# A change to a kernel

A Trainium2 kernel in Tile. Each change is traced through the code before it is run; then its result is given, and at the end why.

## The inputs

From the reference program:

~~~python
D_MODEL = 2048
BATCH = 1
SEQ = 256
DEPTH = 1
DEC_BATCH = 8
DEC_SEQ = 4
PAST_LEN = 2048
PAGE_SIZE = 128
LRU_WIDTH = D_MODEL // 2
LRU_BLOCKS = 8
LRU_BS = LRU_WIDTH // LRU_BLOCKS
LRU_C = 8.0
CONV_W = 4
GLA_HEADS = 4
GLA_DK = D_MODEL // 4 // GLA_HEADS
GLA_DV = D_MODEL // 2 // GLA_HEADS
GLA_RANK = 16
GLA_TAU = 16.0
GLA_CHUNK = 64
MLSTM_HEADS = 4
MLSTM_WIDTH = D_MODEL // 2
MLSTM_DH = MLSTM_WIDTH // MLSTM_HEADS
MLSTM_QKV_BS = 4
MLSTM_NB = MLSTM_WIDTH // MLSTM_QKV_BS
MLSTM_CHUNK = 64
D_FF = 4 * D_MODEL
N_BRANCH = 3
EPS = 1e-6
SPLIT_SIZES = (LRU_WIDTH, GLA_HEADS * GLA_DK, GLA_HEADS * GLA_DK, GLA_HEADS * GLA_DV, GLA_RANK,
               GLA_HEADS * GLA_DV, MLSTM_WIDTH, MLSTM_WIDTH, 2 * MLSTM_HEADS, N_BRANCH * D_MODEL)
D_IN = (LRU_WIDTH + 2 * GLA_HEADS * GLA_DK + 2 * GLA_HEADS * GLA_DV + GLA_RANK
        + 2 * MLSTM_WIDTH + 2 * MLSTM_HEADS + N_BRANCH * D_MODEL)
kernel_name = 'hybrid_rglru_gla_mlstm_decoder_step'
~~~

The reference program's inputs, by name, type and shape:

~~~text
x_prompt: float32 [1, 256, 2048]
x_sample: float32 [8, 4, 2048]
c_prompt: float32 [1, 2048]
c_sample: float32 [8, 2048]
state_lru_h: float32 [1, 8, 1024]
state_lru_conv: float32 [1, 8, 3, 1024]
state_gla: float32 [1, 8, 4, 128, 256]
state_mlstm_C: float32 [1, 8, 4, 256, 256]
state_mlstm_n: float32 [1, 8, 4, 256]
state_mlstm_m: float32 [1, 8, 4]
state_mlstm_conv: float32 [1, 8, 3, 1024]
w_ada: float32 [1, 2048, 12288]
b_ada: float32 [1, 12288]
g_norm1: float32 [1, 2048]
g_norm2: float32 [1, 2048]
w_in: float32 [1, 2048, 12312]
lru_conv_w: float32 [1, 4, 1024]
lru_conv_b: float32 [1, 1024]
lru_w_a: float32 [1, 8, 128, 128]
lru_b_a: float32 [1, 1024]
lru_w_x: float32 [1, 8, 128, 128]
lru_b_x: float32 [1, 1024]
lru_lam: float32 [1, 1024]
gla_w_g2: float32 [1, 16, 512]
gla_b_g: float32 [1, 512]
gla_g_norm: float32 [1, 256]
ml_conv_w: float32 [1, 4, 1024]
ml_conv_b: float32 [1, 1024]
ml_w_q: float32 [1, 256, 4, 4]
ml_w_k: float32 [1, 256, 4, 4]
ml_w_v: float32 [1, 256, 4, 4]
ml_b_if: float32 [1, 8]
ml_g_norm: float32 [1, 256]
w_br_lru: float32 [1, 1024, 2048]
w_br_gla: float32 [1, 1024, 2048]
w_br_ml: float32 [1, 1024, 2048]
w_out: float32 [1, 2048, 2048]
w_ff1: float32 [1, 2048, 8192]
w_ff2: float32 [1, 8192, 2048]
g_final: float32 [2048]
~~~

## The kernel

This version passes the check below. Parts that the changes do not touch are left out, as marked.

~~~python
import math
from contextlib import ExitStack, contextmanager, nullcontext
import concourse.bass as bass
import concourse.tile as tile
from concourse import mybir
from concourse._compat import with_exitstack
F32 = mybir.dt.float32
F32R = mybir.dt.float32r
AF = mybir.ActivationFunctionType
ALU = mybir.AluOpType
AX = mybir.AxisListType
P = 128
D = 2048
KT = D // P
NP = 256
NB = 8
TS = 4
NS = NB * TS
N = NP + NS
# ... lines 20 to 31 left out
def _offsets(spec):
    off, at = {}, 0
# ... lines 34 to 39 left out
B_LRU, B_Q, B_GATE, B_MX, B_MO, B_MG = 0, 2, 6, 8, 10, 12
@with_exitstack
def trunk(ctx, tc, io):
    nc = tc.nc
    PSUM = bass.MemoryType.PSUM
    V, S, G, T, Q = nc.vector, nc.scalar, nc.gpsimd, nc.tensor, nc.sync
    cp = ctx.enter_context(tc.tile_pool(name="cp", bufs=1))
    big = ctx.enter_context(tc.tile_pool(name="big", bufs=1))
    wp = ctx.enter_context(tc.tile_pool(name="wp", bufs=3))
    sp = ctx.enter_context(tc.tile_pool(name="sp", bufs=2))
    pm = ctx.enter_context(tc.tile_pool(name="pm", bufs=4, space=PSUM))
    px = ctx.enter_context(tc.tile_pool(name="px", bufs=2, space=PSUM))
    pi = ctx.enter_context(tc.tile_pool(name="pi", bufs=1, space=PSUM))
    pa = ctx.enter_context(tc.tile_pool(name="pa", bufs=1, space=PSUM))
    ring = ctx.enter_context(tc.tile_pool(name="ring", bufs=1))
# ... lines 55 to 59 left out
    def slot(i, dt=F32):
        shape = [P, 2, 8, N] if dt == F16 else [P, 8, N]
        return big.tile(shape, dt, tag=f"s{i}", name=nm(f"s{i}"))
    def flat(t):
        return t.rearrange("p a n -> p (a n)")
# ... lines 65 to 68 left out
    def sc(shape, tag, bufs=2):
# ... lines 70 to 72 left out
    first = 144
# ... lines 74 to 77 left out
    def Pm(n):
        a, w = POFF[n]
        return par[:, a:a + w]
    ident, eye = C("ident"), C("eye")
    ones = cp.tile([P, P], F32, tag="ones", name="ones")
# ... lines 83 to 95 left out
        def f(h):
            T.matmul(p[:, 0:w], ident[:, 32 * h:32 * h + 1].to_broadcast([P, P]), r[:, 0:w], start=True, stop=True)
        return f
    at = {"raw": (None,), "hi": (None,), "lo": (None,), "n": 0}
    bufs = {"raw": 3, "hi": 3, "lo": 3}
# ... lines 101 to 106 left out
            return sp.tile([P, 1028], dt, tag="st", name=nm("st"), bufs=2)[:, 0:1024]
# ... lines 108 to 110 left out
        return [weight_tile(n) for n in ("raw", "hi", "lo")]
    def stream(w, blk, act, kt, evac, g0=0, width=512, ahead=True, k0=0, kg=2, behind=None, banks=None):
        nm_t = width // P
        pss = banks or [pm.tile([P, 512], F32, tag="mm", name=nm("mm")) for _ in range(nm_t)]
        for g in range(k0 // kg, kt // kg):
            with tc.high_priority() if ahead else nullcontext():
                raw, hi, lo = (t.rearrange("p (k m) -> p k m", k=kg) for t in weight_tiles())
# ... lines 118 to 120 left out
                    pace["lo"] = V.tensor_tensor(out=lo, in0=raw, in1=hi.bitcast(F32), op=ALU.subtract)
            def part(m, kk, i):
                k = kg * g + kk
                ps, ms = pss[m][:, :N], slice(m * P, (m + 1) * P)
# ... lines 125 to 135 left out
            if behind and g == 1:
                for m in range(nm_t):
                    for kk in range(kg):
                        for i in range(2):
                            with tc.issue_after(pace["last"].ins):
                                part(m, kk, i)
            for m in range(nm_t):
                for kk in range(kg):
                    for i in range(2 if behind and g == 1 else 0, 3):
                        part(m, kk, i)
                if g == kt // kg - 1:
                    with tc.high_priority():
                        evac(m, pss[m][:, :N])
            yield
    def power_of_two(p, n, of, keep=None):
        q, t, u = (of[:, i:i + 1] for i in (4, 5, 6))
        V.tensor_reduce(out=q, in_=p[:, 0:n], axis=AX.X, op=ALU.add)
        if keep is not None:
# ... lines 154 to 158 left out
    def rows_total(of, n, p=None):
        p = misc() if p is None else p
        T.matmul(p[:, 0:n], words(ones, 1, BF16), words(of[:, 0:n], 1, BF16), start=True, stop=True)
# ... lines 162 to 164 left out
    def in_order():
        traced = nc.cur_bb.bb.instructions
        n = len(traced)
        yield
        for i in traced[n:]:
            if i.engine in queued:
                tc.add_manual_dep(i, queued[i.engine].name, mybir.DependencyInfo(mybir.DependencyClass.NoSync, mybir.DependencyReason.DATA),
                                  reason="in_order")
            if i.engine in (mybir.EngineType.PE, mybir.EngineType.Activation, mybir.EngineType.DVE):
                queued[i.engine] = i
    taken = {"n": 0, "of": 0}
    def bank():
        taken["n"] += 1
        return longp() if taken["of"] and taken["n"] % taken["of"] == 0 else pm.tile([P, 512], F32, tag="mm", name=nm("mm"))
    class Block:
        def __init__(self, w, blk, width, g0=0, by_act=(0, 2), branch=None):
            self.w, self.blk, self.g0, self.by_act, self.branch = w, blk, g0, by_act, branch
            self.nm_t, self.kg = width // P, 1024 // width
# ... lines 183 to 189 stand in the diff
        def scale(self):
            self.t, self.u = power_of_two(self.p, 4, self.of, None if self.branch is None else self.of[:, 0:1])
            if self.branch in pipe["sums"]:
                self.weigh()
        def weigh(self):
            z = pipe["sums"]["z"]
            V.scalar_tensor_tensor(z, self.of[:, 0:1], pipe["sums"][self.branch], z, ALU.mult, ALU.add)
# ... lines 197 to 203 stand in the diff
        def start(self, act, back, factor):
            if self.branch is not None:
                self.weigh()
            self.c = self.of[:, 7:8]
            V.scalar_tensor_tensor(self.c, self.t, factor, back, ALU.mult, ALU.mult)
            self.act = act
            self.ps = [bank() for _ in range(self.nm_t)]
        def multiply(self, g, hi, lo, ms, kks):
            hi, lo = (t_.rearrange("p (k m) -> p k m", k=self.kg) for t_ in (hi, lo))
            for m in ms:
                for kk in kks:
                    k = self.kg * g + kk
                    xh, xl = self.act(k)
                    for i, (a, x) in enumerate(((hi, xh), (hi, xl), (lo, xh))):
                        pace["last"] = T.matmul(self.ps[m][:, :N], a[:, kk, m * P:(m + 1) * P], x, start=k == 0 and i == 0,
                                                stop=k == 4 * self.kg - 1 and i == 2)
    pipe = {"blocks": [], "places": [], "raws": {}, "pairs": {}, "fetched": 0, "scanned": 0, "converted": 0, "totals": 0, "at": 0,
            "scan": 12, "total": 8, "now": None, "first": None, "before": {}, "after": {}, "sums": {}, "once": (), "when": {}}
    def pipe_fetch():
        while pipe["places"] and pipe["fetched"] < 4 * len(pipe["blocks"]):
            i = pipe["fetched"]
# ... lines 225 to 231 stand in the diff
            i = pipe["scanned"]
            pipe["blocks"][i // 4].scan(i % 4, pipe["raws"][i])
            pipe["scanned"] += 1
    def pipe_total(to):
        while pipe["totals"] < min(to + 1, len(pipe["blocks"])) and pipe["scanned"] >= 4 * pipe["totals"] + 4:
            pipe["blocks"][pipe["totals"]].total()
            pipe["totals"] += 1
    def pipe_convert(to):
        to = min(to, 4 * pipe["totals"] - 1, pipe["converted"] + 1)
        while pipe["converted"] <= to:
            i = pipe["converted"]
            b, g = pipe["blocks"][i // 4], i % 4
            if g == 0:
                b.scale()
            tag = ("uh", "hi", "lo")[i % 3]
            t = (wp if i % 3 else sp).tile([P, 2048], F16, tag=tag, name=nm("pair"), bufs=3)
            pipe["pairs"][i] = t[:, 0:1024], t[:, 1024:2048]
            raw = pipe["raws"].pop(i)
            b.convert(g, raw, *pipe["pairs"][i])
            if i not in pipe["once"]:
                pipe["places"].append(raw)
            pipe["converted"] += 1
            pipe_fetch()
# ... lines 255 to 261 stand in the diff
                with in_order():
                    with ahead():
                        for f in pipe["before"].pop(s, ()):
                            f()
                        if g == 0:
                            b.start(act, back() if callable(back) else back, factor)
                            pipe["now"] = b if pipe["total"] == 8 else None
                            if pre:
                                pre(b.c)
# ... lines 271 to 284 stand in the diff
                    del pipe["pairs"][s]
                    if pipe["first"]:
                        while pipe["first"] and pipe["when"].get(4 * pipe["totals"] + 3, s) <= s - 2 and 4 * pipe["totals"] - 8 <= s:
                            pipe_total(pipe["totals"])
                    elif not pipe["now"]:
                        pipe_total((s + pipe["total"]) // 4)
                    for f in pipe["after"].pop(s, ()):
# ... lines 292 to 298 stand in the diff
        for _ in gen:
            if pace["every"]:
                if pace["n"] >= 0:
                    step(pace["every"][pace["n"] % len(pace["every"])])
# ... lines 303 to 309 stand in the diff
    side = []
    def beside(g):
        side.append(g)
        return g
    def finish(g):
        while g in side:
            if next(g, side) is side:
                side.remove(g)
    ct, th9 = (t288()[:, 0:KT * 9].rearrange("p (k c) -> p k c", k=KT) for _ in range(2))
    Q.dma_start(ct, io["ct"])
    S.activation(th9, ct, AF.Tanh, scale=0.5)
    V.scalar_tensor_tensor(th9, th9, 1.0, ct, ALU.add, ALU.mult)
    silc = cp.tile([P, KT * 9 + 23], F32, tag="silc", name="silc")
    V.memset(silc[:, KT * 9:], 0.0)
    V.tensor_scalar(silc[:, 0:KT * 9].rearrange("p (k c) -> p k c", k=KT), th9, 0.5, None, ALU.mult)
    def words(a, i, dt):
        return a.bitcast(dt).rearrange("p (a two) -> p a two", two=2)[:, :, i]
    mod = cp.tile([P, 6, KT, 9], F32, tag="mod", name="mod")
    modf = mod.rearrange("p j k c -> p (j k c)")
    bada = Pm("bada").rearrange("p (j k) -> p j k", j=6)
    def by_feature(ps, h, n):
        t = t288()[:, 0:n]
        V.transpose(t, ps[:, 256 * h:256 * h + n])
        return t.rearrange("p (m c) -> p m c", c=32)
    slots = {"ids": (None,), "n": 1, "queue": Q}
    halves_of = []
    def raw_tile():
        i = slots["ids"][slots["n"] % len(slots["ids"])]
        slots["n"] += 1
        if i is None:
            return [ring.tile([P, 2048], F32, tag="ag", name=nm("ag"))]
        if i == "xh":
            halves_of.append(0)
            g = 2 * (len(halves_of) % 2)
            return [flat(big.tile([P, 4, N], F32, tag=f"xh{g + j}", name=nm("xc")))[:, 0:1024] for j in range(2)]
        if i == "st":
            return [sp.tile([P, 1028], F32, tag="st", name=nm("st"), bufs=2)[:, 0:1024] for _ in range(2)]
        if i == "uh":
            return [sp.tile([P, 2048], F16, tag="uh", name=nm("uh"), bufs=3).bitcast(F32) for _ in range(2)]
        return [flat(slot(i))[:, 0:2048]]
    def cond_product(name, load, each, cols, stat, finish, kt=KT):
        acc_ = []
        def products(raw, q):
            if not acc_:
                acc_.append(pa.tile([P, 512], F32, tag="pa", name=nm("pa")))
            ps = acc_[0]
# ... lines 356 to 379 left out
    def ada_finish(kind, n=8):
        def finish(h, pv):
# ... lines 382 to 384 left out
            if kind in (SC1, SC2):
                gg = Pm("g1" if kind == SC1 else "g2")
                V.scalar_tensor_tensor(o, o, 1.0, gg[:, r].unsqueeze(2).to_broadcast([P, n, 9]), ALU.add, ALU.mult)
        return finish
    wada = {k: io["wada"][i] for i, k in enumerate((GT1, SH2, SC2, GT2))}
    def silu_c(k):
        return silc[:, 9 * k:9 * k + 32]
    def ada(kind):
        def load(raw, k):
            if len(raw) == 2:
                for h in range(2):
                    slots["queue"].dma_start(raw[h], wada[kind][h, k])
            else:
                slots["queue"].dma_start(raw[0].rearrange("p (h m) -> p h m", h=2), wada[kind][:, k].rearrange("h p m -> p h m"))
        return cond_product(kind, load, 1, 2048, silu_c, ada_finish(kind))
    def ada_half(name, kind, h):
        def load(raw, q):
            for i, r in enumerate(raw):
                n = 2 // len(raw)
                a = 2 * q + n * i
                slots["queue"].dma_start(r.rearrange("p (k m) -> p k m", k=n), wada[kind][h, a:a + n].rearrange("k p m -> p k m"))
        return cond_product(name, load, 2, 1024, silu_c, lambda _, pv: ada_finish(kind)(h, pv))
    def ada_quarter(kind, h):
        def load(raw, q):
            n = 2048 // len(raw)
            for i, r in enumerate(raw):
                Q.dma_start(r, io["wq"][int(kind == SH1), h, q, :, n * i:n * i + n])
        return cond_product(f"{'sh' if kind == SH1 else 'sc'}{h}", load, 4, 512, silu_c, lambda _, pv: ada_finish(kind, 4)(h, pv))
    def shift_product(name, dst, base, each, step):
        nb = 2 * len(dst)
        def load(raw, q):
            for i in range(each):
                k = each * q + i
                w = io["win"][base:base + nb, k // 2, :, 512 * (k % 2):512 * (k % 2) + 512]
                Q.dma_start(raw[0][:, 512 * nb * i:512 * nb * (i + 1)].rearrange("p (b m) -> p b m", b=nb), w.rearrange("b p m -> p b m"))
        def add(d, o, last):
# ... lines 421 to 427 stand in the diff
        def end(h, pv):
            o = sc([P, 8, 9], "cor")
            V.tensor_copy(o, pv[:, :, 0:9])
            shifts.append(beside(add(dst[h], o, shifts[-1] if shifts else None)))
        return cond_product(name, load, each, 512 * nb, lambda k: modf[:, (SH1 * KT + k) * 9:(SH1 * KT + k) * 9 + 32], end, 4)
    done = set()
    held = []
    shifts = []
    def units():
        yield from ada_quarter(SC1, 0)
        for h in range(1, 4):
            yield from ada_quarter(SC1, h)
            yield from ada_quarter(SH1, h)
        yield from ada_quarter(SH1, 0)
        yield from shift_product("corb", (lx,), B_LRU, 2, 2)
        yield from shift_product("cora", (qk, vv), B_Q, 1, 1)
        yield from ada(GT1)
        for h in range(2):
            yield from ada_half(f"sj{h}", SH2, h)
        for h in range(2):
            yield from ada_half(f"sm{h}", SC2, h)
        for h in range(2):
            yield from ada_half(f"gt{h}", GT2, h)
    left = units()
    also = {}
    def load_one():
        u = next(left, None)
        if u:
            held.append((u[0], u[1](), u[2], u[3]))
    late = []
    def evaluate():
        while late:
            late.pop()()
    def visit(n=99):
        evaluate()
        for _ in range(min(n, len(held))):
            name, raw, products, end = held.pop(0)
            products(raw)
            if end:
                done.add(name)
                if name == "gt0":
                    late.append(end)
                else:
                    end()
    def step(cs):
        for c in cs:
            if c == "L":
                load_one()
            elif c == "E":
                evaluate()
            elif c in "VF":
                with tc.high_priority(), tc.issue_after(pace["last"].ins):
                    visit(4 if c == "F" else 99)
            elif c in also:
# ... lines 482 to 487 left out
            visit(len(names) - names[::-1].index(n) if n in names else 99)
    def sumsq(ps, x, k, s):
        if k == 0:
            S.activation(s, x, AF.Square)
            return
        sq = t288()
# ... lines 494 to 506 stand in the diff
        pace["sq"] = S.activation(sq, x, AF.Square)
        if 0 < k < KT - 4:
            G.tensor_tensor(out=s, in0=s, in1=sq, op=ALU.add)
        else:
            pair.append(sq)
        if k == KT - 1:
            with tc.issue_after(pace["last"].ins):
                for i, q in enumerate(pair):
                    T.matmul(ps[:, :N], ones, q, start=i == 0, stop=i == 4)
# ... lines 516 to 524 left out
    def rstd_of(ps):
        return inv_sqrt(row("lf"), ps[:, :N], bias=eps, scale=1.0 / D)
    def smp(a):
        return a[..., NP:N].rearrange("p k (b t) -> p k b t", b=NB)
    def split(dst_h, dst_l, src):
        n = src.shape[1]
        step = 2 if len(src.shape) == 3 else n
        for a in range(0, n, step):
            r = slice(a, min(a + step, n))
            S.activation(dst_h[:, r], src[:, r], AF.Copy)
# ... lines 535 to 542 left out
    xl = [big.tile([P, n, N], F32R, tag=f"xl{i}", name=nm("xl")) for i, n in enumerate((9, 7))]
# ... lines 544 to 546 left out
    ps = longp()
# ... lines 548 to 553 left out
        def f(m, p):
            S.copy(dst[:, base + m, :], p)
        return f
    slots.update(ids=(3, 4, 5, 6, 7, None, "st", "uh"), n=0)
    for u in range(4):
        load_one()
    for u in range(4):
        for k in range(2 * u, min(2 * u + 2, 4)):
            sq = t288()
# ... lines 563 to 573 left out
    def samples(x, r, kind, op, V=V):
        xs, h = x[:, :, NP:N], pair_in(xh, r.start)[:, :, NP:N]
        V.tensor_tensor(out=smp(x), in0=smp(x), in1=mod[:, kind, r, 1:9].unsqueeze(3).to_broadcast([P, 2, NB, TS]), op=op)
# ... lines 577 to 581 left out
        return V.tensor_tensor(out=low(r.start, 2)[:, :, NP:N], in0=xs, in1=h.bitcast(F32), op=ALU.subtract)
    def scale(k, order=None):
# ... lines 584 to 587 left out
        def now(e):
# ... lines 589 to 609 left out
        V.tensor_tensor(out=x[:, :, NP:N], in0=x[:, :, NP:N], in1=rs[:, NP:N].unsqueeze(1).to_broadcast([P, 2, NS]), op=ALU.mult)
# ... lines 611 to 640 left out
        V.tensor_tensor(out=smp(x), in0=smp(x), in1=sh_u[:, r, 1:9].unsqueeze(3).to_broadcast([P, 2, NB, TS]), op=ALU.add)
        V.tensor_copy(h, xs)
        V.tensor_tensor(out=x16[0][:, r, 1, NP:N], in0=xs, in1=h, op=ALU.subtract)
# ... lines 644 to 670 left out
        def f(m, p):
            d = dst[:, base + m, :]
            V.tensor_tensor(out=d, in0=d, in1=p, op=ALU.add)
# ... lines 674 to 681 left out
    def norm_part():
        for k in range(2 * len(sums) + 4, 2 * len(sums) + 6):
            sq = ssq if k == 4 else t288()
# ... lines 685 to 720 left out
    also.update(X=more_x, N=norm_part)
# ... lines 722 to 725 left out
    def conv_tile(x, y, w, b, m):
        S.activation(y[:, m, 0:NP], x[:, m, 0:NP], AF.Identity, bias=b[:, m:m + 1], scale=w[:, m, 3:4])
# ... lines 728 to 730 left out
    def conv(x, y, w, b, state, cout, scr, tiles=range(8)):
        w = w.rearrange("p (k j) -> p k j", k=8)
        f = flat(scr)
# ... lines 734 to 753 left out
            conv_tile(x, y, w, b, m)
            yield
    def lru():
        while not shifts or shifts[0] in side:
            yield
        def log_sigmoid():
            lam = Pm("lam")
# ... lines 761 to 787 stand in the diff
        for m in range(4):
            conv_tile(lx, uc, Pm("lcw").rearrange("p (k j) -> p k j", k=8), Pm("lcb"), m)
            yield
            next(rest, None)
            yield
        hb, ls2, ls4 = res
# ... lines 794 to 796 left out
        wa = flat(wax)[:, 0:1024].rearrange("p (n d) -> p n d", n=8)
        wx = flat(wax)[:, 1024:2048].rearrange("p (n d) -> p n d", n=8)
        G.dma_start(flat(wax)[:, 0:2048], io["lruw"])
        yield from conv(lx, uc, Pm("lcw"), Pm("lcb"), "lst", "o_lconv", slot(1), range(4, 8))
        thr, thi, tt = slot(5), slot(0), slot(1)
        aa = thr
        ps = {}
        for n in range(8 + 2):
            if n >= 2:
                i = n - 2
                for j, t in ((0, thr), (1, thi)):
                    S.activation(t[:, i, :], ps.pop((i, j))[:, :N], AF.Tanh, bias=hb[:, j, i:i + 1], scale=0.5)
                S.activation(tt[:, i, :], thr[:, i, :], AF.Tanh, bias=ls2[:, i:i + 1], scale=ls2[:, i:i + 1])
                S.activation(aa[:, i, :], thr[:, i, :], AF.Exp, bias=ls4[:, i:i + 1], scale=ls4[:, i:i + 1])
            if n < 8:
                for j, w in ((0, wa), (1, wx)):
                    ps[n, j] = misc()
                    T.matmul(ps[n, j][:, :N], w[:, n, :], uc[:, n, :], start=True, stop=True)
# ... lines 815 to 825 left out
        st = sc([P, 8, NB], "lh0", 1)
        V.tensor_tensor(out=st, in0=aa[:, :, NP:N:TS], in1=Pm("h0").rearrange("p (k b) -> p k b", k=8), op=ALU.mult)
        V.tensor_tensor(out=thi[:, :, NP:N:TS], in0=thi[:, :, NP:N:TS], in1=st, op=ALU.add)
# ... lines 829 to 831 left out
        for h in range(8):
            r = slice(h * N, (h + 1) * N)
            V.tensor_tensor_scan(flat(hh)[:, r], flat(aa)[:, r], flat(thi)[:, r], 0.0, ALU.mult, ALU.add)
# ... lines 835 to 837 left out
        G.tensor_copy(ho[:, :, 0:1], hh[:, :, NP - 1:NP])
        G.tensor_copy(ho[:, :, 1:9], hh[:, :, NP + 3:N:TS])
        G.dma_start(io["o_lh"], ho)
        yield from measured(ylru, hh, slot(0, F16), "lam0", 0)
    ready_ = []
    def branches():
# ... lines 844 to 850 stand in the diff
        y16 = dst
        for h in range(4):
            S.activation(pipe["junk"][:, 0:2 * N], flat(src[:, 2 * h:2 * h + 2]), AF.Square, accum_out=of[:, h:h + 1])
            if h == 1:
                yield
        yield
        p = rows_total(of, 4)
        yield
        t, u = power_of_two(p, 4, of, of[:, 0:1])
        V.tensor_scalar(of[:, 0:1], of[:, 0:1], 16.0, None, ALU.mult)
        if branch == 0:
            z.append(sc([P, 8], "lam3", 1))
            V.memset(z[0], 0.0)
            pipe["sums"]["z"] = z[0][:, 0:1]
        pipe["sums"][branch] = of[:, 0:1]
        for h in range(4):
            r = slice(2 * h, 2 * h + 2)
            S.activation(y16[:, 0, r], src[:, r], AF.Copy, scale=u)
# ... lines 869 to 877 left out
    for w, first_, n in ((io["win2"], 0, 4),):
        pipe["blocks"] += [Block(w, first_ + i, 256) for i in range(n)]
    def branch_blocks(br, w):
        gates_of = [[Block(io["win2"], 2 * (B_MG - B_GATE + 4 * br + b) + i, 256) for i in range(2)] for b in range(4)]
        outs = [Block(io[w], b, 512, branch=br) for b in range(4)]
        if br == 0:
            pipe["blocks"] += [*sum(gates_of, []), *outs]
        else:
            for g, o in zip(gates_of, outs):
                pipe["blocks"] += [*g, o]
    branch_blocks(0, "wbl")
    pipe["blocks"] += [Block(io["win2"], 2 * (B_MX - B_GATE) + i, 256) for i in range(4)]
    branch_blocks(1, "wbg")
    pipe["blocks"] += [Block(io["win2"], 2 * (B_MO - B_GATE) + i, 256) for i in range(4)]
    branch_blocks(2, "wbm")
    pipe["blocks"] += [Block(io["wout"], i, 256) for i in range(8)]
    for hb in range(9):
        if hb < 8:
            pipe["blocks"] += [Block(io["wf1"], 4 * hb + i, 256, by_act=(0,)) for i in range(4)]
        if hb:
            pipe["blocks"] += [Block(io["wf2"], i, 512, g0=4 * (hb - 1), by_act=(0, 2, 3)) for i in range(4)]
    xlw, wsum = [], []
    wn_of = sc([P, 8], "sums", 6)
    def pipe_begin():
        assert len(last16) == 1
        xlw.append(big.tile([P, 9 * N], F32, tag="xl0", name=nm("xw")))
        pipe["junk"] = xlw[0][:, 2048:2560].bitcast(BF16)
        once = [sp.tile([P, 2048], F16, tag="uh", name=nm("uh"), bufs=3).bitcast(F32) for _ in range(2)]
        pipe["once"] = (2, 3)
        pipe["places"] += [xlw[0][:, 0:1024], xlw[0][:, 1024:2048], *once]
        with in_order(), ahead():
            pipe_fetch()
# ... lines 910 to 916 stand in the diff
            S.activation(pipe["junk"][:, 0:512], wn_[:, 0:512], AF.Square, accum_out=wn_of[:, 0:1])
            rows_total(wn_of, 1, p[:, 400:401])
            pipe_convert(0)
    blocks = [(B_Q, qk, 0), (B_Q + 1, qk, 4), (B_Q + 2, vv, 0), (B_Q + 3, vv, 4), (B_LRU, lx, 0), (B_LRU + 1, lx, 4)]
    every(". X X X NL NL NNL NNLF LL L LF L L L LF L L L LF L L L L FL L L L . FL L L L . FL L ZL FL L L . V" + 8 * " .")
    also.update(Z=lambda: slots.update(ids=(5, 6, None, 7), n=0))
    beside(finals())
    halves_ = beside(halves16())
    for q in range(4):
        for i, (b, dst, base) in enumerate(blocks if q < 3 else blocks[4:] + blocks[:4]):
# ... lines 927 to 931 left out
            banks = [misc(), misc()] + [pm.tile([P, 512], F32, tag="mm", name=nm("mm")) for _ in range(2)] if i % 2 else None
# ... lines 933 to 935 left out
            if q == 3 and i == 1:
                lru_ = beside(branches())
                wn_ = sp.tile([P, 1028], F32, tag="st", name=nm("st"), bufs=2)
                Q.dma_start(wn_[:, 0:512], io["wsm"])
    drain("cora")
    visit()
    every("")
    slots.update(queue=G)
    hselr = cp.tile([P, 4], F32R, tag="hselr", name="hselr")
    with tc.issue_after(pace["hi"].ins):
        S.activation(hselr, C("hsel"), AF.Copy)
# ... lines 947 to 953 stand in the diff
        pipe_fetch()
        pipe_convert(3)
        pipe_convert(3)
        pipe_scan(7)
    def narrow_parts():
        wt, wu = power_of_two(wsum[0][:, 400:401], 1, wn_of)
        V.tensor_tensor(out=wn_of[:, 7:8], in0=wt, in1=back1(), op=ALU.mult)
        S.activation(wnh, wn_[:, 0:512], AF.Copy, scale=wu)
        V.scalar_tensor_tensor(wnl, wn_[:, 0:512], wu, wnh, ALU.mult, ALU.subtract)
    sm = cp.tile([P, N], F32, tag="sm", name="sm")
    def narrow():
        p = wsum[0]
        for i in range(4):
            for n, (a, b) in enumerate(((wnh, 0), (wnh, 1), (wnl, 0))):
                for j in range(4):
                    k = 4 * i + j
                    T.matmul(p[32 * j:32 * j + 32, :N], a[:, 32 * k:32 * k + 32], act_x(k)[b], start=i == 0 and n == 0, stop=i == 3 and n == 2)
        S.activation(sm, p[:, :N], AF.Copy, scale=wn_of[:, 7:8])
    sg = slot(2)
    def gate_silu(m, p, c):
        z, th = t288(), t288()
# ... lines 975 to 982 stand in the diff
    def softlog(dst, p, bias, tmp):
        S.activation(tmp, p, AF.Abs, bias=bias)
        V.tensor_scalar(dst, p, bias, 0.0, ALU.add, ALU.min)
    def by_sequence(qm, q):
        G.memset(qm, 0.0)
        G.tensor_copy(qm.rearrange("p n (b j) -> p n b j", b=NB)[:, :, :, 0:TS], q)
# ... lines 989 to 994 left out
        V.tensor_tensor(out=dst, in0=src.unsqueeze(1).to_broadcast([P, 4, NS]), in1=C("head").unsqueeze(2).to_broadcast([P, 4, NS]), op=ALU.mult)
# ... lines 996 to 1005 left out
    def rounded(dst, src):
        S.activation(dst[0], src, AF.Copy)
        V.tensor_tensor(out=dst[1], in0=src, in1=dst[0].bitcast(F32), op=ALU.subtract)
        return dst
    K_LO, V_LO = ((32, 64), (96, 128)), ((64, 128),)
    def spread(vx, v, half):
        for b in range(4 * half, 4 * half + 4):
            S.activation(vx[:, b], v.bitcast(F32), AF.Copy, scale=C("bcol")[:, b:b + 1])
    def steps(at):
        for s in range(max(at) + 1):
            for f in at.get(s, ()):
                f()
            yield
    def squares(dst, o):
        t = t288(), t288()
        for e in range(2):
            S.activation(t[e], o[:, e], AF.Square)
        V.tensor_tensor(out=dst, in0=t[0], in1=t[1], op=ALU.add)
# ... lines 1024 to 1030 left out
        V.tensor_tensor(out=t[:, 1], in0=r, in1=t[:, 0].bitcast(F32), op=ALU.subtract)
# ... lines 1032 to 1037 left out
        V.tensor_tensor(out=z[:, a], in0=z[:, a], in1=p[:, :N].unsqueeze(1).to_broadcast([P, 2, N]), op=ALU.mult)
# ... lines 1039 to 1044 left out
    def gla():
# ... lines 1046 to 1061 left out
        V.tensor_tensor(out=g_cs[:, 0:4], in0=g_cs[:, 0:4], in1=ee[:, 0:4], op=ALU.subtract)
# ... lines 1063 to 1072 left out
        V.tensor_tensor(out=dp, in0=csp[:, :, :, 63:64].to_broadcast([P, 4, 4, 64]), in1=csp, op=ALU.subtract)
        css, ds_ = smp(cs), smp(d_)
        V.tensor_tensor(out=ds_, in0=css[:, :, :, 3:4].to_broadcast([P, 4, NB, TS]), in1=css, op=ALU.subtract)
# ... lines 1076 to 1083 left out
        S.activation(d_, d_, AF.Exp, scale=TAU)
        kd = kk_[:, 0:4, :]
        V.tensor_tensor(out=kd, in0=ke, in1=d_, op=ALU.mult)
        yield
        V.tensor_tensor(out=ke, in0=ke, in1=ee[:, 4:8], op=ALU.mult)
# ... lines 1089 to 1110 left out
        V.tensor_tensor(out=asb, in0=p[:, P:P + NS], in1=C("slo"), op=ALU.max)
# ... lines 1112 to 1141 left out
        for h in range(5):
            if h < 4:
                st = sp.tile([P, 1028], F32, tag="st", name=nm("st"), bufs=2)[:, 0:1024].rearrange("p (c e) -> p c e", c=4)
# ... lines 1145 to 1176 left out
        sq = [bb[:, h * N:h * N + N] for h in range(4)]
# ... lines 1178 to 1180 left out
        tiles, vxs, pos = {}, {}, {}
        def first():
# ... lines 1183 to 1187 left out
            tiles[n] = sp.tile([P, 1028], F32, tag="st", name=nm("st"), bufs=2)
            G.dma_start(tiles[n][:, 0:1024], io["gla"][n])
# ... lines 1190 to 1222 left out
        at = {}
# ... lines 1224 to 1266 left out
                gt = ring.tile([P, 2048], F32, tag="ag", name=nm("ag"))[:, 0:4 * N].rearrange("p (k n) -> p k n", k=4)
# ... lines 1268 to 1309 left out
    slots.update(ids=(None, 7), n=0)
# ... lines 1311 to 1327 left out
        S.activation(rt, rt, AF.Exp, scale=-1.0)
        S.activation(rt, rt, AF.Ln, bias=1.0)
        yield
        V.tensor_tensor(out=lf, in0=lf, in1=rt, op=ALU.subtract)
        V.tensor_tensor_scan(gc, one, lf, 0.0, ALU.mult, ALU.add)
        yield
        V.tensor_tensor(out=ar, in0=ar, in1=gc, op=ALU.subtract)
# ... lines 1335 to 1338 left out
        V.tensor_tensor(out=rt[:, NP:N:TS], in0=ar[:, NP:N:TS], in1=m0, op=ALU.max)
# ... lines 1340 to 1342 left out
        V.tensor_tensor(out=gm, in0=gc, in1=mr, op=ALU.add)
# ... lines 1344 to 1349 left out
        S.activation(xr, gm, AF.Exp, scale=-1.0)
# ... lines 1351 to 1354 left out
        V.tensor_tensor(out=bt(rt[:, NP:N]), in0=bt(ar[:, NP:N]), in1=mrs[:, :, 3:4].to_broadcast([P, NB, TS]), op=ALU.subtract)
# ... lines 1356 to 1359 left out
        V.tensor_tensor(out=bt(srow[:, 2, :]), in0=m0.unsqueeze(2).to_broadcast([P, NB, TS]), in1=mrs, op=ALU.subtract)
# ... lines 1361 to 1365 left out
        V.tensor_tensor(out=srow, in0=srow, in1=eye.unsqueeze(1).to_broadcast([P, 3, NS]), op=ALU.mult)
        scol = sc([P, 3], "scol", 1)
        V.tensor_reduce(out=scol, in_=srow, axis=AX.X, op=ALU.add)
        csm = sc([P, 4, NB], "csm", 1)
        V.tensor_tensor(out=csm, in0=csr.unsqueeze(1).to_broadcast([P, 4, NB]), in1=C("hsel").unsqueeze(2).to_broadcast([P, 4, NB]), op=ALU.mult)
# ... lines 1371 to 1381 left out
        gates_.update(mr=mr, xr=xr, scol=scol, csb=csb, col=col)
# ... lines 1383 to 1388 left out
    def mlstm():
# ... lines 1390 to 1403 left out
        V.tensor_tensor(out=w4, in0=Pm("wk4").rearrange("p (n c d) -> p n c d", n=8, c=4),
                        in1=Pm("wq").rearrange("p (n d) -> p n d", n=8).unsqueeze(2).to_broadcast([P, 8, 4, 4]), op=ALU.mult)
        V.tensor_reduce(out=wqk, in_=w4, axis=AX.X, op=ALU.add)
# ... lines 1407 to 1469 left out
        S.activation(psb, psb, AF.Exp, scale=-1.0)
        V.tensor_tensor(out=psb, in0=psb, in1=C("smask"), op=ALU.mult)
# ... lines 1472 to 1485 left out
        V.tensor_tensor(out=qt.rearrange("p (h i) -> p h i", h=4), in0=p[:, 0:256].rearrange("p (h i) -> p h i", h=4),
                        in1=cib.unsqueeze(2).to_broadcast([P, 4, 2 * NS]), op=ALU.mult)
        V.transpose(e0[:, 2048:2304], qt)
        V.tensor_tensor(out=psb, in0=psb, in1=pc[:, 0:NS], op=ALU.mult)
# ... lines 1490 to 1513 left out
                cst = sp.tile([P, 1028], F32, tag="st", name=nm("st"), bufs=2)
# ... lines 1515 to 1544 left out
        V.tensor_tensor(out=vn, in0=C("head").unsqueeze(2).to_broadcast([P, 4, NB]), in1=C("bcol").unsqueeze(1).to_broadcast([P, 4, NB]), op=ALU.mult)
# ... lines 1546 to 1549 left out
        s9 = flat(slot(9))
        mn = sc([P, 2], "gn5", 1)
        V.tensor_scalar(mn, Pm("mn"), 0.5, None, ALU.mult)
        sq = [row(n) for n in ("ar", "mr", "rt", "rr")]
        rs = []
        tiles, vxs, pos = {}, {}, {}
# ... lines 1556 to 1565 left out
            tiles[n] = sp.tile([P, 1028], F32, tag="st", name=nm("st"), bufs=2) if i < 2 else s9[:, 1028 * (i - 2):1028 * (i - 1)]
# ... lines 1567 to 1589 left out
        def update(n):
            h, q = n // 4, n % 4
            s4 = tiles[n].rearrange("p (b d e) -> p b d e", b=2, d=2)
            for i in range(2):
                b = 2 * q + i
                pu = misc().rearrange("p (d e) -> p d e", d=2)
                for d in range(2):
                    T.matmul(pu[:, d], kp[:, h, d * P:(d + 1) * P], vxs[h][:, b, :], start=True, stop=True)
                for d in range(2):
                    s = s4[:, i, d, 0:256]
                    V.scalar_tensor_tensor(s, s, csb[:, h, b:b + 1], pu[:, d], ALU.mult, ALU.add)
                s = s4[:, i, :, 256]
                V.scalar_tensor_tensor(s, s, csb[:, h, b:b + 1], pnb[:, h, :, b], ALU.mult, ALU.add)
# ... lines 1603 to 1615 left out
        at = {}
        def do(s, f, *a):
            at.setdefault(s, []).append(lambda: f(*a))
        def pair(k):
# ... lines 1620 to 1643 left out
        def last():
# ... lines 1645 to 1668 left out
    slots.update(ids=(None,), n=0, queue=Q)
# ... lines 1670 to 1674 left out
    slots.update(ids=(None, "st", 5), n=0)
# ... lines 1676 to 1678 left out
    slots.update(ids=("xh", "xh", 8, 9, None, "st", 6, 7, "xh", "xh", 8, 9, 2, 3, None, "st"), n=0)
# ... lines 1680 to 1691 left out
        V.tensor_tensor(out=t.rearrange("p (b t) -> p b t", b=NB), in0=z[:, NP:N].rearrange("p (b t) -> p b t", b=NB),
                        in1=mod[:, kind, k, 1:9].unsqueeze(2).to_broadcast(bc), op=ALU.mult)
# ... lines 1694 to 1747 left out
    def hidden_rows(hb):
        of = hof[hb % 2]
        S.activation(of[:, 8:16], of[:, 8:16], AF.Square, accum_out=of[:, 0:1])
    def hidden_total(hb):
        tail["p"] = misc()
        T.matmul(tail["p"][:, 0:1], ones, hof[hb % 2][:, 0:1], start=True, stop=True)
    def hidden_part(hb, i):
        if i == 0:
            hback[hb] = power_of_two(tail["p"], 1, hof[hb % 2])
        r = slice(2 * i, 2 * i + 2)
        hi, lo = (hx[hb % 2][:, j, r] for j in range(2))
        S.activation(hi, h[:, r], AF.Copy, scale=hback[hb][1])
        V.scalar_tensor_tensor(lo, h[:, r], hback[hb][1], hi, ALU.mult, ALU.subtract)
    def ev_1(hb):
        def ev(i, p, c):
            r = t288()
            S.activation(r, p, AF.Relu, scale=c)
            S.activation(h[:, i, :], r, AF.Square, accum_out=hof[hb % 2][:, 8 + i:9 + i])
# ... lines 1766 to 1771 left out
    def ev_2(hb):
        def ev(k, p, c):
            a = facc[k // 8][:, k % 8, :]
            if hb == 0:
                S.activation(a, p, AF.Copy, scale=c)
                return
            x = x2[k // 8][:, k % 8, :]
            if hb < 7:
                V.scalar_tensor_tensor(a, p, c, a, ALU.mult, ALU.add)
                if hb == 6:
# ... lines 1782 to 1785 left out
                V.tensor_scalar(g, g, c, None, ALU.mult)
            resid(x, p, GT2, k)
            sumsq_last(tail["pss"], x, k, tail["ssum"])
            if k < KT - 4:
                S.activation(x, x, AF.Copy, scale=Pm("gf")[:, k:k + 1])
        return ev
# ... lines 1792 to 1798 stand in the diff
    for i in range(4):
        pipe["before"][s0 + i] = [lambda k=k: second_norm(k) for k in range(4 * i, 4 * i + 4)]
    slots.update(ids=(9, None, "st"), n=0)
    every("E L . . L . . L . . . . . . . . . . . . . . . . . . . . . . . . . . . . . . . . . . . . . V . .")
    for hb in range(9):
        if hb < 8:
            run(feed(4, lambda k: (y16[k // 4][:, 0, k % 4, :], y16[k // 4][:, 1, k % 4, :]), ev_1(hb), xback, by_k=hb == 0))
            s = pipe["at"]
            at_ = pipe["after"]
            hidden_rows(hb)
            at_.setdefault(s, []).append(lambda hb=hb: hidden_total(hb))
            for i in range(4):
                at_.setdefault(s + 1 + 2 * i, []).append(lambda hb=hb, i=i: hidden_part(hb, i))
        if hb == 1:
            facc.extend((slot(6), slot(7)))
        if hb == 7:
            drain("gt1")
        if hb == 8:
            tail.update(pss=pa.tile([P, 512], F32, tag="pa", name=nm("pa")), ssum=row("gc"))
        if hb:
            x = hx[(hb - 1) % 2]
            run(feed(4, lambda k, x=x: (x[:, 0, k, :], x[:, 1, k, :]), ev_2(hb - 1), lambda hb=hb: hback[hb - 1][0]))
    with tc.issue_after(pace["sq"].ins):
        for k in range(12, 14):
            x = x2[1][:, k - 8, :]
            S.activation(x, x, AF.Copy, scale=Pm("gf")[:, k:k + 1])
    rs = rstd_of(tail["pss"])
    for i, (a, b) in enumerate(((0, 1), (1, 3), (3, 6), (6, 8), (8, 11), (11, 14), (14, 16))):
        t = x2[a // 8][:, a % 8:(b - 1) % 8 + 1, :]
        with tc.high_priority():
            if b <= 14:
                V.tensor_tensor(out=t, in0=t, in1=rs.unsqueeze(1).to_broadcast([P, b - a, N]), op=ALU.mult)
            else:
                for k in range(a, b):
                    x = x2[1][:, k - 8, :]
                    V.scalar_tensor_tensor(x, x, Pm("gf")[:, k:k + 1], rs, ALU.mult, ALU.mult)
            (Q, S)[i % 2].dma_start(io["o_y"][:, a:b, :], t)
OUTS = {"o_y": (P, KT, N), "o_lh": (P, 8, 9), "o_lconv": (P, 8, 27), "o_mconv": (P, 8, 27), "o_gla_p": (P, 4, 256),
# ... lines 1837 to 1857 left out
def kernel(**inputs):
# ... lines 1859 to 1870 left out
    def flat(v):
        return v.reshape(v.shape[0], -1)
# ... lines 1873 to 1931 left out
~~~

## The check

Each version is built for the chip and then run in the instruction-level simulator with its race detector on. The run must end, and the outputs must be finite and agree with the reference within bounds. A version can fail by a data race, a semaphore race, a deadlock, NaN or inf, wrong values, a read of memory that it has not written, or a refusal by the build. The simulator fills memory that was never written with NaN and refuses most reads of bytes that still belong to an earlier tile. Tile gives a tile its slot at its first write; tiles of one tag take their slots in the order in which the code first writes them, while other ready work may be reordered; a deadlock over slots is found when the kernel is built.

## Change 1, to the kernel above

~~~diff
--- before.py
+++ after.py
@@ -183,7 +183,9 @@
         def scan(self, g, raw):
             if g == 0:
                 self.of = sc([P, 8], "sums", 6)
-            pace["hi"] = S.activation(pipe["junk"], raw, AF.Square, accum_out=self.of[:, g:g + 1])
+            if pace["scan"]:
+                pace["hi"] = pace["scan"]
+            pace["scan"] = S.activation(pipe["junk"], raw, AF.Square, accum_out=self.of[:, g:g + 1])
         def total(self):
             p = pipe["first"].pop(0) if pipe["first"] else pipe["now"].ps[-1][:, N:N + 4] if pipe["now"] else None
             self.p = rows_total(self.of, 4, p)
@@ -197,7 +199,7 @@
             self.branch = None
         def convert(self, g, raw, hi, lo):
             if g in self.by_act:
-                pace["hi"] = S.activation(hi, raw, AF.Copy, scale=self.u)
+                pace["scan"] = S.activation(hi, raw, AF.Copy, scale=self.u)
             else:
                 V.tensor_scalar(hi, raw, self.u, None, ALU.mult)
             pace["lo"] = V.scalar_tensor_tensor(lo, raw, self.u, hi, ALU.mult, ALU.subtract)
@@ -225,7 +227,7 @@
             b, raw = pipe["blocks"][i // 4], pipe["places"].pop(0)
             Q.dma_start(raw, b.w[b.blk, b.g0 + i % 4])
             pipe["raws"][i] = raw
-            pipe["when"][i] = pipe["at"] if i > 8 else -2
+            pipe["when"][i] = pipe["at"] if i > 14 else i // 4 - 1
             pipe["fetched"] += 1
     def pipe_scan(to):
         while pipe["scanned"] <= to and pipe["scanned"] < pipe["fetched"]:
@@ -255,7 +257,33 @@
     def ahead():
         return tc.high_priority(offset=1000000)
     def feed(count, act, evac, back, factor=1.0, pre=None, by_k=None):
-        for j in range(count):
+        if by_k:
+            s = pipe["at"]
+            two = pipe["blocks"][s // 4:s // 4 + 2]
+            for g in range(4):
+                with in_order():
+                    with ahead():
+                        for f in pipe["before"].pop(s + g, ()):
+                            f()
+                        for b in two if g == 0 else ():
+                            b.start(act, back() if callable(back) else back, factor)
+                            pipe["now"] = None
+                        pipe_convert(s + (7, 9, 10, 11)[g])
+                        pipe_scan(s + 2 * g + pipe["scan"])
+                    for kk in range(two[0].kg):
+                        for i, b in enumerate(two):
+                            b.multiply(g, *pipe["pairs"][s + 4 * i + g], range(b.nm_t), (kk,))
+                    if g == 3:
+                        with ahead():
+                            for i, b in enumerate(two):
+                                for m in range(b.nm_t):
+                                    evac(i * b.nm_t + m, b.ps[m][:, :N], b.c)
+                    for i in range(2):
+                        del pipe["pairs"][s + 4 * i + g]
+                    pipe_total((s + 2 * g + pipe["total"]) // 4)
+                pipe["at"] += 2
+                yield
+        for j in range(2 if by_k else 0, count):
             for g in range(4):
                 s = pipe["at"]
                 b = pipe["blocks"][s // 4]
@@ -271,14 +299,10 @@
                         pipe_convert(s + 7)
                         pipe_scan(s + pipe["scan"])
                     ms, kks = range(b.nm_t), range(b.kg)
-                    if by_k and j == 0:
-                        for kk in kks:
-                            b.multiply(g, *pipe["pairs"][s], ms, (kk,))
                     for m in ms:
                         if pipe["now"] and g == 0 and m == ms[-1] and not pipe["first"]:
                             pipe_total(s // 4 + 2)
-                        if not (by_k and j == 0):
-                            b.multiply(g, *pipe["pairs"][s], (m,), kks)
+                        b.multiply(g, *pipe["pairs"][s], (m,), kks)
                         if g == 3:
                             with ahead():
                                 evac(j * b.nm_t + m, b.ps[m][:, :N], b.c)
@@ -292,7 +316,7 @@
                         f()
                 pipe["at"] += 1
                 yield
-    pace = {"every": (), "n": 0, "last": None}
+    pace = {"every": (), "n": 0, "last": None, "scan": None}
     def every(p, skip=0):
         pace.update(every=p.split(), n=-skip)
     def run(gen):
@@ -303,7 +327,7 @@
                 pace["n"] += 1
             for g in list(side):
                 with tc.high_priority(), ExitStack() as behind:
-                    for e in ("last", "prod") if pipe["at"] else ("last", "lo", "hi", "prod"):
+                    for e in ("last", "lo", "hi", "prod"):
                         behind.enter_context(tc.issue_after(pace[e].ins))
                     if next(g, side) is side:
                         side.remove(g)
@@ -421,7 +445,7 @@
             while last in side:
                 yield
             for m in range(8):
-                V.tensor_scalar(d[:, m, 0:NP], d[:, m, 0:NP], o[:, m, 0:1], None, ALU.add)
+                S.activation(d[:, m, 0:NP], d[:, m, 0:NP], AF.Identity, bias=o[:, m, 0:1])
                 if m % step == step - 1:
                     yield
             G.tensor_tensor(out=smp(d), in0=smp(d), in1=o[:, :, 1:9].unsqueeze(3).to_broadcast([P, 8, NB, TS]), op=ALU.add)
@@ -494,13 +518,14 @@
         pace["sq"] = S.activation(sq, x, AF.Square)
         if k < KT - 3:
             G.tensor_tensor(out=s, in0=s, in1=sq, op=ALU.add)
-            sq = s
-        elif k == KT - 3:
-            pair.append(sq)
-        elif k == KT - 2:
-            V.tensor_tensor(out=sq, in0=sq, in1=pair.pop(), op=ALU.add)
-        if k in (KT - 4, KT - 2, KT - 1):
-            pace["sum"] = T.matmul(ps[:, :N], ones, sq, start=k == KT - 4, stop=k == KT - 1)
+            return
+        pair.append(sq)
+        if k == KT - 2:
+            pair.append(pair.pop(0))
+            V.tensor_tensor(out=pair[0], in0=pair[0], in1=pair.pop(1), op=ALU.add)
+        if k == KT - 1:
+            for i, q in enumerate((s, pair.pop(0), pair.pop(0))):
+                pace["sum"] = T.matmul(ps[:, :N], ones, q, start=i == 0, stop=i == 2)
     pair = []
     def sumsq_last(ps, x, k, s):
         sq = s if k == 0 else t288()
@@ -761,27 +786,28 @@
             e, s, z, a_ = (sc([P, 8], f"lam{i}", 1) for i in range(4))
             S.activation(e, lam, AF.Abs)
             S.activation(e, e, AF.Exp, scale=-1.0)
-            V.tensor_scalar(s, e, 2.0, None, ALU.add)
+            G.tensor_scalar(s, e, 2.0, None, ALU.add)
             V.reciprocal(s, s)
-            V.tensor_tensor(out=s, in0=s, in1=e, op=ALU.mult)
-            V.tensor_tensor(out=z, in0=s, in1=s, op=ALU.mult)
-            V.memset(a_, 1.0 / 19)
+            G.tensor_tensor(out=s, in0=s, in1=e, op=ALU.mult)
+            G.tensor_tensor(out=z, in0=s, in1=s, op=ALU.mult)
+            G.memset(a_, 1.0 / 19)
             for n in range(8, -1, -1):
-                V.tensor_tensor(out=a_, in0=a_, in1=z, op=ALU.mult)
-                V.tensor_scalar(a_, a_, 1.0 / (2 * n + 1), None, ALU.add)
+                G.tensor_tensor(out=a_, in0=a_, in1=z, op=ALU.mult)
+                G.tensor_scalar(a_, a_, 1.0 / (2 * n + 1), None, ALU.add)
                 if n in (6, 3):
                     yield
-            V.tensor_tensor(out=a_, in0=a_, in1=s, op=ALU.mult)
+            G.tensor_tensor(out=a_, in0=a_, in1=s, op=ALU.mult)
             ls = sc([P, 8], "lam4", 1)
-            V.tensor_scalar(ls, lam, 0.0, None, ALU.min)
-            V.scalar_tensor_tensor(ls, a_, -2.0, ls, ALU.mult, ALU.add)
+            G.tensor_scalar(ls, lam, 0.0, None, ALU.min)
+            G.tensor_scalar(a_, a_, -2.0, None, ALU.mult)
+            G.tensor_tensor(out=ls, in0=ls, in1=a_, op=ALU.add)
             yield
             ls2, ls4 = sc([P, 8], "lam5", 1), sc([P, 8], "lam6", 1)
-            V.tensor_scalar(ls2, ls, 2.0, None, ALU.mult)
-            V.tensor_scalar(ls4, ls, 4.0, None, ALU.mult)
+            G.tensor_scalar(ls2, ls, 2.0, None, ALU.mult)
+            G.tensor_scalar(ls4, ls, 4.0, None, ALU.mult)
             hb = sc([P, 2, 8], "hb", 1)
-            V.tensor_scalar(hb[:, 0, :], Pm("ba"), 0.5, None, ALU.mult)
-            V.tensor_scalar(hb[:, 1, :], Pm("bx"), 0.5, None, ALU.mult)
+            G.tensor_scalar(hb[:, 0, :], Pm("ba"), 0.5, None, ALU.mult)
+            G.tensor_scalar(hb[:, 1, :], Pm("bx"), 0.5, None, ALU.mult)
             res.extend((hb, ls2, ls4))
         res, rest = [], log_sigmoid()
         uc = slot(4)
@@ -844,7 +870,12 @@
         yield from lru()
         while not ready_:
             yield
-        yield from gla()
+        g = gla()
+        for _ in range(7):
+            next(g)
+            next(g)
+            yield
+        yield from g
     z = []
     def measured(y, src, dst, tag, branch):
         of = sc([P, 8], tag, 1)
@@ -910,7 +941,7 @@
     def pipe_first():
         p = longp()
         wsum.append(p)
-        pipe["first"] = [p[:, N + 4 * i:N + 4 * i + 4] for i in range(6)]
+        pipe["first"] = [p[:, N + 4 * i:N + 4 * i + 4] for i in range(8)]
         with in_order(), ahead():
             pipe_scan(3)
             pipe_total(0)
@@ -947,7 +978,9 @@
     halve_rest(3, last16.pop())
     xlw.append(big.tile([P, 2048], F32, tag="xl1", name=nm("xw")))
     raw3 = [wp.tile([P, 1024], F32, tag="raw", name=nm("raw"), bufs=3) for _ in range(3)]
-    pipe["places"] += [*raw3, xlw[1][:, 0:1024], xlw[1][:, 1024:2048]]
+    spare = [t[:, 1024 * i:1024 * i + 1024] for t in (flat(slot(6)), flat(slot(7))) for i in range(2)]
+    pipe["once"] = (2, 3, 9, 10, 11, 12)
+    pipe["places"][0:0] = [*raw3, xlw[1][:, 0:1024], xlw[1][:, 1024:2048], *spare]
     w16 = wn_.bitcast(F16)
     wnh, wnl = (w16[:, 1024 + 512 * i:1536 + 512 * i] for i in range(2))
     with in_order(), ahead():
@@ -975,8 +1008,8 @@
         S.activation(z, p, AF.Copy, scale=c)
         S.activation(th, z, AF.Tanh, scale=0.5)
         V.scalar_tensor_tensor(sg[:, m, :], th, 1.0, z, ALU.add, ALU.mult)
-    every("L L L L V . . .")
-    slots.update(ids=(6, 7, "st", None), n=0)
+    every("L . V . . .")
+    slots.update(ids=(None,), n=0)
     pipe["after"][7] = [narrow]
     pipe["before"][2] = [narrow_parts]
     run(feed(4, act_x, gate_silu, back1))
@@ -1792,7 +1825,7 @@
     big8, big3 = flat(slot(8)), flat(slot(3))
     pipe["places"] += [t[:, 1024 * i:1024 * i + 1024] for t in (big8, big3) for i in range(2)]
     pipe.update(scan=14, total=10, now=None)
-    taken["of"] = 5
+    taken.update(of=5, n=0)
     scaled(3)
     rs = rstd_of(pss)
     s0 = pipe["at"]
~~~

### Trace

1. Hunks in diff order.
   - `scan`/`convert`: `pace["hi"]` now lags one scan, through a new `pace["scan"]`.
   - `pipe_fetch`: `when` is `i // 4 - 1` up to index 14.
   - `feed`: the `by_k` case runs two blocks side by side for four steps, and the old `by_k` branches go.
   - `pace`: gains the key "scan". `run` queues side work behind four instructions always.
   - `add`: the shift moves from VectorE to ScalarE.
   - `sumsq`: three matmuls are issued together at `k == KT - 1`.
   - `log_sigmoid`: [P, 8] work moves to GpSimd.
   - `branches`: `gla` is stepped twice per turn seven times.
   - `pipe_first`: 8 column groups instead of 6.
   - Places: `spare` adds the halves of slots 6 and 7, with `pipe["once"] = (2, 3, 9, 10, 11, 12)`.
   - The gate phase loads only through `None`. `taken` resets `n`.

2. `pace["scan"]` starts as None, and `if pace["scan"]` guards it. `pace["hi"]` is already used by `tc.issue_after(pace["hi"].ins)` before the pipeline phase. Each recorded instruction is earlier in trace order, so these edges point backward. Closed.

3. `pipe_first`: the last group is columns 288+28 to 288+32 = 320. The narrow sum sits at column 400, and a bank holds 512 fp32. The groups are disjoint. Each `rows_total` is a single start/stop matmul that overwrites its own columns, so cleared bits in that bank do not hurt finished sums. Closed.

4. `add`: `S.activation(..., AF.Identity, bias=o[:, m, 0:1])` reads an SBUF [P, 1] bias, which is legal on ScalarE. The in-place shape equals the old one. In `log_sigmoid` every GpSimd operand is SBUF. `a_ * -2` followed by an add equals the old fused form, and nothing printed reads `a_` afterward. Closed.

5. `sumsq`: `k < KT - 3` adds into `s` and returns. At k = 13 the list is [q13]. At k = 14 it is [q13, q14], and rotation gives [q14, q13]; `pair.pop(1)` takes q13, and q14 holds both. At k = 15 the list is [q14, q15], so the matmuls use s, q14 and q15 with start on the first and stop on the third. All 16 terms are counted. Closed.

6. The `by_k` feed: pair i shares its tag with pairs i − 3, i − 6 and i − 9 (three tags, three buffers each). At g = 1 the target is s+9, replacing s, which was deleted after g = 0. At g = 2 the target s+10 finds the buffers of s+1 and s+4 free, and at g = 3 the target s+11 those of s+2 and s+5; all are deleted by then. Totals after g = 0 reach (s+10)//4 = s/4+2, so block s/4+2 may convert at g = 1. `at` advances by 8 in four steps, and `before` is popped for s to s+3, matching `pipe["before"][s0 + i]`. Closed.

7. Which fetch index lands in which place? `pipe_begin` adds four places, xl0 first half, xl0 second half and two uh tiles, and fetches indices 0 to 3. The list is then empty and `fetched` is 4. `once` is (2, 3).

8. `pipe_first` scans 0 to 3, totals block 0 and calls `pipe_convert(0)`. There `to = min(0, 3, 1) = 0`, so index 0 is converted. Index 0 is not in `once`, so `pipe["places"].append(raw)` runs, and the same loop body ends with `pipe_fetch()`. Its loop condition is only a non-empty list and `fetched` below the block count. Index 4 therefore takes the first half of xl0 at once, and the list is empty again.

9. Does `pipe_first` run before the spare insertion? Its call is on left-out lines. Lines 936 to 974 are all printed and do not call it, while `narrow_parts` needs `wsum[0]`, and `pipe_convert(3)` does nothing with `totals` at 0. The prologue conversions thus make sense only if it ran earlier, inside the q loop.

10. With `fetched` at 5, `pipe["places"][0:0] = [...]` followed by `pipe_fetch()` gives:
    - 5, 6, 7: the three `raw3` tiles.
    - 8, 9: the two halves of xl1.
    - 10, 11: the two halves of slot 6.
    - 12, 13: the two halves of slot 7.
    
    Converting index 1 then frees xl0's second half for 14. The total of indices 0 to 14 agrees with `i > 14`.

11. The spare halves are thus 10 to 13, but `once` names 9 to 12. Index 9 retires xl1's second half, which is merely a lost permanent place. Index 13 is not named, so after its conversion `pipe["places"].append(raw)` recycles the second half of slot 7. Is it later dropped? A later fetch index occupying that place is above 13 and never in `once`, so it rotates for the whole pipeline.

12. Who else takes slot 7? `slots.update(ids=(None, 7), n=0)` makes `raw_tile` return a new `flat(slot(7))`. Another list has `6, 7`, and `facc.extend((slot(6), slot(7)))` takes a new tile at `hb == 1`. Tag s7 lives in a pool with `bufs=1`, so a new tile's first write waits for release of the old one, and the release depends on all accessors of the old tile, including weight fetches, scans and conversions through the last wf2 blocks.

13. Does that wait close into a cycle? At `hb == 1`, `ev_2(0)` writes `facc[1]` in slot 7. Its slot needs the old tile's last accesses, which belong to later blocks. Those scans and conversions are traced inside `in_order`, chained on each engine behind earlier ones, and their fetches need places freed by earlier conversions. On ScalarE the chain contains `S.activation(a, p, AF.Copy, scale=c)`, the very write that waits. Later conversions cannot issue before it, and it cannot get its slot before them. Priority cannot break this. The earlier `ids=(None, 7)` load may meet the same wait first.

14. The slot 6 halves, 10 and 11, are retired as intended. The `gla` stepping reorders trace positions; its body is largely left out and adds no printed fault.

15. Weighing: the arithmetic, bank and operand changes close. The off-by-one between `once` and the actual fetch indices leaves slot 7 in permanent rotation while the code later claims the same single-buffer slot. The forecast is a slot deadlock found when the kernel is built. The remaining uncertainty is the left-out call site of `pipe_first`.

Verdict before the run: it deadlocks (chance of passing: 14 in 100).

### Result

The version deadlocked.

~~~text
DeadlockException: Deadlock detected!
Tile s9_542_4423 (needed by I-4431, InstMemset from kernel.py::1020) is waiting for a slot of tag 's9' of pool 'big' (bufs=1); all of that tag's slots are held by s9_23_201.
Tile s7_475_3633 (needed by I-3634, InstDMACopy from kernel.py::422) is waiting for a slot of tag 's7' of pool 'big' (bufs=1); all of that tag's slots are held by s7_387_2780.
Tile ag_505_4051 (needed by I-4052, InstDMACopy from kernel.py::422) is waiting for a slot of tag 'ag' of pool 'ring' (bufs=1); all of that tag's slots are held by ag_486_3817.
Tile s3_506_4053 (needed by I-4056, InstDMACopy from kernel.py::1081) is waiting for a slot of tag 's3' of pool 'big' (bufs=1); all of that tag's slots are held by s3_479_3714.
Tile mm_557_4578 (needed by I-4586, InstMatmult from kernel.py::220) is waiting for a slot of tag 'mm' of pool 'pm' (bufs=4); all of that tag's slots are held by mm_518_4188, mm_519_4189, mm_538_4390, mm_539_4391.
If the tiles on a line above must be live at the same time, raise bufs= for their tag or give some of them another tag.
  line 1946, in kernel: with tile.TileContext(nc, schedule_with_timeline_sim=True) as tc:
~~~

## Trying a fix

Step 11 found the mismatch, and step 12 the later claim by `slots.update(ids=(None, 7), n=0)`. In the message `s7_475_3633` is likely that load, and `s7_387_2780` the spare tile. `once` must name 10 to 13, so that both spare slots retire and xl1 rotates.

~~~diff
--- before.py
+++ after.py
@@ -980,5 +980,5 @@
     raw3 = [wp.tile([P, 1024], F32, tag="raw", name=nm("raw"), bufs=3) for _ in range(3)]
     spare = [t[:, 1024 * i:1024 * i + 1024] for t in (flat(slot(6)), flat(slot(7))) for i in range(2)]
-    pipe["once"] = (2, 3, 9, 10, 11, 12)
+    pipe["once"] = (2, 3, 10, 11, 12, 13)
     pipe["places"][0:0] = [*raw3, xlw[1][:, 0:1024], xlw[1][:, 1024:2048], *spare]
     w16 = wn_.bitcast(F16)
~~~

Indices 10 to 13 now leave slots 6 and 7 after their conversions, and index 9 gives back its half of xl1. Seven places stay in rotation, as in the passing kernel. Index 20 is fetched at the conversion of 9, ahead of its use. The other waits in the message likely stood behind slot 7. Remaining risks are the longer life of the bank with eight column groups, the paired `by_k` feed and a race that the deadlock hid. Chance of passing: 77 in 100.

The patched version passed the check.

The pass confirms that naming 10 to 13 removes the deadlock; the patched version was not run on a chip. The patch cures the fault and gives up no part of the change. That the waiting load came from the `(None, 7)` list, and that the other waits stood behind slot 7, stays unproven: the message lists the waits for slots, not the orderings that close them into a cycle. The paired `by_k` feed and the eight column groups passed, but no run tested either alone. The printed lines show no other place to mend.

## Why change 1 failed

A slot's release depends on all accessors of its tile, and tag s7 has one slot by the `bufs=1` of `big`. A half of slot 7 that stays in `pipe["places"]` keeps gaining accessors, so the tile must leave the rotation before a later tile claims the tag. That is Tile's release rule. Before the change, `(2, 3)` named exactly the two uh places, and neither slot 6 nor slot 7 held pipeline weights there.

On a chip. The build stops while the instructions are being ordered, so no program exists and nothing reaches a chip.

The trace in hindsight. The forecast was right, and for the right cause. Steps 8, 10 and 11 decided it.

Step 13 is false in "the very write that waits", said of `S.activation(a, p, AF.Copy, scale=c)`: the waiter printed for slot 7 is an InstDMACopy. Its aside that an earlier load "may meet the same wait first" fits better, though the message does not show which `ids` list made that load.

Step 9 rested on the left-out call of `pipe_first`. The passing run bears its reading out: had the spare halves been indices 9 to 12, the patched list would have left index 9 in rotation, in slot 6. The `i > 14` agreement in step 10 did not discriminate, since index 14 follows with or without the early conversion.

Step 8 misstates the bound on `fetched`, which is `4 * len(pipe["blocks"])` and not the block count; nothing rests on it.

To carry over. When places are retired by fetch index, count every earlier conversion that also triggers a fetch, and check which buffer each listed index really holds before a later tile claims its single-buffer tag.
